# A change to a kernel

A Trainium2 kernel in Tile. Each change is traced through the code before it is run; then its result is given, and at the end why.

## The inputs

From the reference program:

~~~python
D_MODEL = 1024
BATCH = 1
SEQ = 1024
DEPTH = 1
MEM_LEN = 256
EPS = 1e-6
ATTN_HEADS = 8
ATTN_KV_HEADS = 2
ATTN_HEAD_DIM = 64
ATTN_GROUP = ATTN_HEADS // ATTN_KV_HEADS
WINDOW = 128
ATTN_BLOCK = 128
ROPE_THETA = 10000.0
DN_HEADS = 4
DN_HEAD_K = 128
DN_HEAD_V = 128
DN_CONV = 5
DN_CHUNK = 64
N_DIRS = 2
CROSS_HEADS = 4
CROSS_HEAD_DIM = D_MODEL // CROSS_HEADS
D_FF = -(-8 * D_MODEL // (3 * 256)) * 256
ATTN_WIDTH = ATTN_HEADS * ATTN_HEAD_DIM
DN_WIDTH = DN_HEADS * DN_HEAD_V
MIX_WIDTH = ATTN_WIDTH + DN_WIDTH
DN_QKV = DN_HEADS * (2 * DN_HEAD_K + DN_HEAD_V)
IN_SIZES = [ATTN_WIDTH, ATTN_KV_HEADS * ATTN_HEAD_DIM, ATTN_KV_HEADS * ATTN_HEAD_DIM,
            DN_QKV, DN_WIDTH, N_DIRS * DN_HEADS, N_DIRS * DN_HEADS]
IN_COLS = int(np.sum(IN_SIZES))
IN_SPLITS = [int(v) for v in np.cumsum(IN_SIZES)[:-1]]
kernel_name = 'hybrid_swa_gdn_memory_block'
_drawn_inputs = setup_inputs
def setup_inputs(seed: int = 0) -> dict:
    key = jax.random.key(seed)
    ks = jax.random.split(key, 24)
    f32 = jnp.float32
    def dense(k, fan_in, fan_out):
        return jax.random.normal(k, (DEPTH, fan_in, fan_out), f32) * fan_in ** -0.5
    def gain(k, n):
        return 1.0 + 0.02 * jax.random.normal(k, (DEPTH, n), f32)
    x = jax.random.normal(ks[0], (BATCH, SEQ, D_MODEL), f32)
    mem = jax.random.normal(ks[1], (BATCH, MEM_LEN, D_MODEL), f32)
    offsets = jax.random.randint(ks[2], (BATCH, 1), 0, 4096, dtype=jnp.int32)
    positions = jnp.arange(SEQ, dtype=jnp.int32)[None, :] + offsets
    dt = jnp.exp(jax.random.uniform(ks[3], (DEPTH, N_DIRS, DN_HEADS), f32)
                 * (np.log(0.1) - np.log(0.001)) + np.log(0.001))
    return {
        'x': x,
        'mem': mem,
        'positions': positions,
        'g_mix_pre': gain(ks[4], D_MODEL),
        'w_in': dense(ks[5], D_MODEL, IN_COLS),
        'conv_w': jax.random.normal(ks[6], (DEPTH, DN_CONV, DN_QKV), f32) * DN_CONV ** -0.5,
        'a_log': jnp.log(jax.random.uniform(ks[7], (DEPTH, N_DIRS, DN_HEADS), f32, 1.0, 16.0)),
        'dt_bias': dt + jnp.log(-jnp.expm1(-dt)),
        'g_dn_out': gain(ks[8], DN_HEAD_V),
        'attn_sink': 0.5 * jax.random.normal(ks[9], (DEPTH, ATTN_HEADS), f32),
        'w_out': dense(ks[10], MIX_WIDTH, D_MODEL),
        'g_mix_post': gain(ks[11], D_MODEL),
        'g_cross_pre': gain(ks[12], D_MODEL),
        'g_mem': gain(ks[13], D_MODEL),
        'w_cq': dense(ks[14], D_MODEL, D_MODEL),
        'w_ckv': dense(ks[15], D_MODEL, 2 * D_MODEL),
        'w_co': dense(ks[16], D_MODEL, D_MODEL),
        'g_cross_post': gain(ks[17], D_MODEL),
        'g_ffn_pre': gain(ks[18], D_MODEL),
        'w_gate_up': dense(ks[19], D_MODEL, 2 * D_FF),
        'w_down': dense(ks[20], D_FF, D_MODEL),
        'g_ffn_post': gain(ks[21], D_MODEL),
    }
def setup_inputs(seed=0):
    import zlib
    import numpy as np
    out = dict(_drawn_inputs(seed))
    spreads = {}
    factors = {'g_dn_out': 3.718,
     'attn_sink': 8.0,
     'g_mix_post': 3.567,
     'g_cross_pre': 4.563,
     'g_mem': 2.925,
     'g_cross_post': 13.354,
     'g_ffn_pre': 11.726,
     'g_ffn_post': 21.67}
    for name, (base, spread) in spreads.items():
        noise = np.random.default_rng([zlib.crc32(name.encode()), seed]).standard_normal(out[name].shape)
        drawn = base * np.exp(spread * noise) if base else spread * noise
        out[name] = __import__('jax').numpy.asarray(drawn.astype(out[name].dtype))
    for name, factor in factors.items():
        out[name] = (out[name] * factor).astype(out[name].dtype)
    return out
~~~

## The kernel

This version passes the check below. Parts that the changes do not touch are left out, as marked.

~~~python
import math
from contextlib import ExitStack
import numpy as np
import concourse.bass as bass
import concourse.tile as tile
from concourse import mybir
from concourse._compat import with_exitstack
F32 = mybir.dt.float32
F32R = mybir.dt.float32r
I32 = mybir.dt.int32
AF = mybir.ActivationFunctionType
ALU = mybir.AluOpType
AX = mybir.AxisListType
PSUM = bass.MemoryType.PSUM
DRAM = bass.MemoryType.DRAM
P = 128
S = 1024
D = 1024
KT = D // P
NT = S // P
HALF = 512
FF = 2816
EPS = 1e-6
NEG = -1.0e30
AHEAD = 300
ML = 256
EARLY = 4
ORDER_1 = "D0 P0 D1 P1 D2 P2 D3 P3 B0 B1".split()
ORDER_2 = "G0 G1 G2 G3 L0 L1 V A4 A0 A1 W L2 L3 W W A2 A3 W".split()
ORDER_3 = ("M " + "s01 W K " * 5 + "s01 K " * 3 + "s01 V V").split()
_NAMES = ["ident", "mUi", "mLi", "m5", "m6", "band0", "band1", "band2", "mU", "mL", "ones"]
_AT = {n: i * P for i, n in enumerate(_NAMES)}
_ROPE_AT = len(_NAMES) * P
_NCONST = _ROPE_AT + 2
# ... lines 35 to 66 left out
):
# ... lines 68 to 72 left out
        def dump(name, ap):
            pass
    def f32(ap):
        return ap.bitcast(F32)
    def bc(ap, axis, shape):
        return ap.unsqueeze(axis).to_broadcast(list(shape))
    def split(hi, lo, src, scale=None, eng=None):
        if scale is None:
            nc.scalar.copy(hi, src)
            (eng or nc.vector).tensor_tensor(lo, src, f32(hi), ALU.subtract)
        else:
            nc.scalar.activation(hi, src, AF.Identity, scale=scale)
            nc.vector.scalar_tensor_tensor(lo, src, scale, f32(hi), ALU.mult, ALU.subtract)
    def pool(name, bufs, **kw):
        return tc.tile_pool(name=name, bufs=bufs, reuse_waits="tile", **kw)
    cst = ctx.enter_context(pool("cst", 1))
    off = ctx.enter_context(pool("off", 1, side="right"))
    nc.gpsimd.memset(off.tile([P, 8], F32, name="off"), 0.0)
    dram = ctx.enter_context(tc.tile_pool(name="dram", bufs=1, space=DRAM))
    wp = ctx.enter_context(pool("wp", 2))
    def load_w(src, k, n, eng=None, after=None):
        with tc.high_priority(AHEAD):
            raw = wp.tile([P, k, n], F32, tag="wraw", name="wraw")
            with ExitStack() as order_:
                if after:
                    order_.enter_context(tc.issue_after(after.ins))
                nc.sync.dma_start(raw, src.rearrange("(k p) n -> p k n", p=P))
            hi = wp.tile([P, k, n], F32R, tag="whi", name="whi")
            lo = wp.tile([P, k, n], F32R, tag="wlo", name="wlo")
            split(hi, lo, raw, eng=eng)
        return hi, lo
    ident = cst.tile([P, P], F32, name="ident")
    mhalf = cst.tile([P, 16], F32, name="mhalf")
    nc.gpsimd.memset(mhalf, -0.5)
    cols = cst.tile([P, P], F32, name="cols")
# ... lines 108 to 110 left out
    C = sm.tile([P, C1 - C0], F32, name="C")
    mU_r = sm.tile([P, P], F32R, name="mU_r")
    mL_r = sm.tile([P, P], F32R, name="mL_r")
    prm = sm.tile([P, 24], F32, name="prm")
    nega = sm.tile([P, 8], F32, name="nega")
# ... lines 116 to 119 left out
    pcv = ExitStack()
# ... lines 121 to 123 left out
    CE = early.tile([P, 400], F32, name="CE")[:, 0:_NCONST - C1]
    cm = {n: (C[:, a - C0:a - C0 + P] if a < C1 else CE[:, a - C1:a - C1 + P]) for n, a in _AT.items() if n != "ident"}
    rope_f, rope_s = (CE[:, _ROPE_AT - C1 + i:_ROPE_AT - C1 + i + 1] for i in range(2))
    def rstd_of(rs, ss, n, eps):
        w = ss.shape[-1]
        nc.gpsimd.tensor_scalar(rs, ss, n, eps, ALU.mult, ALU.add)
        nc.gpsimd.tensor_tensor(rs, rs, mhalf[:, :w], ALU.pow)
    gain_at = {"cross": 60, "mem": 60 + KT, "ffn": 60 + 2 * KT}
    r0 = 60 + 3 * KT
    def gain(n, k):
        return cols[:, gain_at[n] + k:gain_at[n] + k + 1]
    gdn = cols[:, r0:r0 + 1]
    sink = prm[:, 16:24]
    d_q = dram.tile([512, S], F32, name="d_q")
    d_k = dram.tile([P, S], F32, name="d_k")
    d_v = dram.tile([NT, P, P], F32, name="d_v")
    d_gate = dram.tile([512, S], F32, name="d_gate")
    d_kv = [dram.tile([NT, P, 2, 4, P], F32, name=f"d_kv{g}") for g in range(2)]
    d_pz = [[dram.tile([NT, P, 2, 2, P], F32, name=f"d_pz{g}{d}") for d in range(2)] for g in range(2)]
    d_u = [dram.tile([2, NT, P, P], F32, name=f"d_u{g}") for g in range(2)]
    d_inv = [[dram.tile([2, 2, NT, 4, 32, 32], F32, name=f"d_inv{g}{i}") for i in range(2)] for g in range(2)]
    d_beta = dram.tile([64, P], F32, name="d_beta")
    d_mix = dram.tile([D, S], F32, name="d_mix")
    d_mk = dram.tile([D, ML], F32, name="d_mk")
    d_mv = dram.tile([2, P, D], F32, name="d_mv")
    d_x1 = dram.tile([S, D], F32, name="d_x1")
    d_x2 = dram.tile([S, D], F32, name="d_x2")
# ... lines 151 to 156 left out
    def small():
        return ps.tile([P, 512], F32, tag="ps", name="ps")
    xts = [t1.tile([P, D], F32, tag="xt", name="xt", bufs=6) for _ in range(6)]
    gmix = t1.tile([P, D], F32, tag="gmix", name="gmix", bufs=1)
# ... lines 161 to 167 left out
    for hf in range(2):
        hi = hx.tile([P, KT, HALF], F32R, name=f"hhi{hf}")
        lo = hx.tile([P, KT, HALF], F32R, name=f"hlo{hf}")
        for j in range(4):
            t = 4 * hf + j
            xt = xts[t] if t < 6 else t1.tile([P, D], F32, tag="xt", name="xt", bufs=6)
            if t >= 6:
                nc.sync.dma_start(xt, x[t * P:(t + 1) * P, :])
            junk = t1.tile([P, D], F32, tag="junk", name="junk", bufs=1)
            ss = t1.tile([P, 1], F32, tag="ss", name="ss", bufs=4)
            nc.scalar.activation(junk, xt, AF.Square, accum_out=ss)
            rs = t1.tile([P, 1], F32, tag="rs", name="rs", bufs=4)
# ... lines 180 to 190 left out
    rows = early.tile([P, P], F32, name="rows")
# ... lines 192 to 196 left out
    pt = small()
# ... lines 198 to 208 left out
    def gemm_b(whi, wlo, act, psums, nk=KT):
        for ah, p_ in zip(act, psums):
            for k in range(nk):
                for i, (w, a) in enumerate(((whi, 0), (whi, 1), (wlo, 0))):
                    nc.tensor.matmul(p_, w[:, k, :], ah[a][:, k, :], start=(k == 0 and i == 0),
                                     stop=(k == nk - 1 and i == 2))
    def proj(src_cols, eng=None):
        whi, wlo = load_w(src_cols, KT, P, eng)
        pp = [pg.tile([P, 512], F32, tag="pg", name="pg") for _ in range(2)]
        gemm_b(whi, wlo, hT, pp)
        return pp
# ... lines 220 to 223 left out
    def conv(pp, ci):
        cp = tcv.tile([P, S + 4], F32, tag="cp", name="cp", bufs=2)
        nc.gpsimd.memset(cp[:, 0:2], 0.0)
        nc.gpsimd.memset(cp[:, S + 2:S + 4], 0.0)
        acc = tcv.tile([P, S], F32, tag="acc", name="acc", bufs=3)
# ... lines 229 to 236 left out
    def dcols(i, h):
        return w_in[:, 768 + (4 * i + h) * P:768 + (4 * i + h + 1) * P]
    ws = [load_w(dcols(i, 0), KT, P, after=xload[t]) for i, t in ((1, 1), (0, 3))]
    pps = [[None, None], [None, None]]
    for hf in range(2):
        for i in range(2):
            pps[i][hf] = pg.tile([P, 512], F32, tag="pg", name="pg")
# ... lines 244 to 247 left out
    wab = t1.tile([P, KT, 16], F32, tag="wab", name="wab", bufs=1)
    nc.sync.dma_start(wab, w_in[:, 2816:2832].rearrange("(k p) n -> p k n", p=P))
    wabr = t1.tile([P, KT, P], F32R, tag="wabr", name="wabr", bufs=1)
# ... lines 251 to 253 left out
    abT = t1.tile([32, S], F32, tag="abT", name="abT", bufs=1)
    for hf in range(2):
        pp = pg.tile([P, 512], F32, tag="pg", name="pg")
# ... lines 257 to 261 left out
    pt = small()
# ... lines 263 to 265 left out
    ab = t1.tile([P, NT, 16], F32, tag="ab", name="ab")
# ... lines 267 to 269 left out
    def s64(n):
        return t1.tile([P, NT, 8], F32, tag=n, name=n)
# ... lines 272 to 283 left out
    G = sm.tile([P, 2, 4, NT], F32, name="G")
    beta = sm.tile([P, 2, 4, NT], F32, name="beta")
# ... lines 286 to 292 left out
    ghi = sm.tile([P, 2, 4, NT], F32, name="ghi")
    glo = sm.tile([P, 2, 4, NT], F32, name="glo")
    ghr = t1.tile([P, 2, 4, NT], F32R, tag="ghr", name="ghr")
# ... lines 296 to 298 left out
    pt = small()
    pv = pt[:, 0:192].rearrange("p (s d n) -> p s d n", s=3, d=2)
# ... lines 301 to 304 left out
    EG = sm.tile([P, 3, 2, 4, NT], F32, name="EG")
    pv = pt[:, 0:192].rearrange("p (s d h c) -> p s d h c", s=3, d=2, h=4)
# ... lines 307 to 309 left out
    MAGIC = 12582912.0
# ... lines 311 to 313 left out
    sinT = rt.tile([P, S], F32, name="sinT")
    cosT = rt.tile([P, S], F32, name="cosT")
    for hf in range(2):
        sl = slice(hf * HALF, (hf + 1) * HALF)
        posi = t1.tile([P, HALF], I32, tag="posi", name="posi", bufs=1)
        nc.sync.dma_start(posi, positions[0, sl].partition_broadcast(P))
        ang = t1.tile([P, HALF], F32, tag="ang", name="ang", bufs=1)
        nc.vector.tensor_copy(ang, posi)
        nc.vector.tensor_scalar(ang, ang, rope_f, None, ALU.mult)
        rn = t1.tile([P, HALF], F32, tag="rn", name="rn", bufs=1)
# ... lines 324 to 335 left out
    pt = small()
    nc.tensor.transpose(pt[0:64, 0:P], beta.rearrange("p d h c -> p (d h c)"), ident)
    bT = sm.tile([64, P], F32, name="bT")
    nc.scalar.copy(bT, pt[0:64, 0:P])
    nc.sync.dma_start(d_beta, bT)
    nEG = sm.tile([P, 2, 4, NT], F32, name="nEG")
    nc.vector.tensor_scalar(nEG, EG[:, 0], -1.0, None, ALU.mult)
    dmask = sm.tile([P, 4, 32], F32, name="dmask")
# ... lines 344 to 346 left out
    def together(gens):
        gens = list(gens)
        while gens:
            gens = [g for g in gens if next(g, g) is not g]
    def prep(h, kc, qc, vc):
        g, hh = h // 2, h % 2
        def part(b):
            c4 = slice(4 * b, 4 * b + 4)
            def turned(src):
                p_ = small()
                for j in range(4):
                    o = (4 * b + j) * P
                    nc.tensor.transpose(p_[:, j * P:(j + 1) * P], src[:, o:o + P], ident)
                return p_.rearrange("p (c n) -> p c n", c=4)
            pa = small()
            n = 0
            for d, (mi, ml) in enumerate((("mUi", mL_r), ("mLi", mU_r))):
                for part in (ghi, glo):
                    gm = t2.tile([P, 4, P], F32R, tag="gm", name="gm")
# ... lines 366 to 368 left out
            E = t2.tile([P, 4, P], F32, tag="E", name="E")
            nc.scalar.activation(E, pa.rearrange("p (c n) -> p c n", c=4), AF.Exp)
            kv = t2.tile([P, 4, 4, P], F32, tag="kv", name="kv")
            for src, i, n, e in ((kc, 0, 1.0, EPS), (qc, 3, float(P), P * EPS)):
                yield
                pk = turned(src)
                ss = t2.tile([P, 4], F32, tag="ss4", name="ss4", bufs=4)
                for j in range(4):
                    jk = t2.tile([P, P], F32, tag="jk", name="jk")
                    nc.scalar.activation(jk, pk[:, j, :], AF.Square, accum_out=ss[:, j:j + 1])
                rs = t2.tile([P, 4], F32, tag="rs4", name="rs4", bufs=4)
# ... lines 380 to 390 left out
            for i in (2, 3):
# ... lines 392 to 395 left out
                if i == 2:
                    U = t2.tile([P, 4, P], F32, tag="U", name="U")
                    nc.vector.tensor_tensor(U, p_, E, ALU.mult)
                    nc.sync.dma_start(d_u[g][hh, c4].rearrange("c p n -> p c n"), U)
                else:
                    pc = t2.tile([P, 4, P], F32, tag="pc", name="pc")
                    nc.vector.tensor_tensor(pc, p_, E, ALU.mult)
                    for d, mi in enumerate(("mUi", "mLi")):
                        pm = t2.tile([P, 4, P], F32, tag="pm", name="pm")
# ... lines 405 to 407 left out
    def base_inverse(g):
        V = tb.tile([P, 32, 32], F32, tag="V", name="V", bufs=1)
# ... lines 410 to 413 left out
        bB = tb.tile([P, 32], F32, tag="bB", name="bB", bufs=1)
# ... lines 415 to 417 left out
        A = tb.tile([P, 32, 32], F32, tag="A", name="A", bufs=1)
# ... lines 419 to 423 left out
        tmp = tb.tile([P, 256], F32, tag="tmpb", name="tmpb", bufs=1)
# ... lines 425 to 437 left out
    def levels(h):
        g, hh = h // 2, h % 2
        def blocks(name):
            return tl_.tile([P, NT, 32], F32, tag=name, name=name, bufs=1)
        def fetch(dst, i, d):
            nc.sync.dma_start(dst, d_inv[g][i][d, hh].rearrange("c b r s -> (b r) c s"))
# ... lines 444 to 455 left out
        def part(b):
            c4 = slice(4 * b, 4 * b + 4)
            def wide(name):
                return tl_.tile([P, 4, P], F32, tag=name, name=name, bufs=2)
            L5, L6, D5, D6 = wide("L5"), wide("L6"), wide("D5"), wide("D6")
            Z = [wide("Z0"), wide("Z1")]
# ... lines 462 to 472 left out
            def pair(lt, mv, dd, w):
                yield
                p_ = small()[:, 0:4 * w].rearrange("p (c n) -> p c n", c=4)
                for c in range(4):
                    nc.tensor.matmul(p_[:, c, :], lt[:, c, :], mv[:, c, :], start=True, stop=True)
                bs = tl_.tile([P, 4, 64], F32, tag="bs", name="bs", bufs=2)[:, :, 0:w]
                nc.scalar.copy(bs, p_)
                yield
                p_ = small()[:, 0:4 * w].rearrange("p (c n) -> p c n", c=4)
                for c in range(4):
                    nc.tensor.matmul(p_[:, c, :], dd[:, c, :], bs[:, c, :], start=True, stop=True)
                return p_
            p_ = yield from pair(L5, m5[:, c4, :], D5, 32)
            z5 = tl_.tile([P, 4, 32], F32, tag="z5", name="z5", bufs=2)
# ... lines 487 to 491 left out
            mov6 = tl_.tile([P, 4, 64], F32, tag="mov6", name="mov6", bufs=2)
# ... lines 493 to 502 left out
    def window(n, g):
# ... lines 504 to 508 left out
        kr = tw.tile([P, 384], F32, tag="kr", name="kr", bufs=1)[:, 0:w]
        qr = tw.tile([P, 4, P], F32, tag="qr", name="qr", bufs=1)
# ... lines 511 to 513 left out
        vr = tw.tile([P, 3, 64], F32, tag="vr", name="vr", bufs=1)[:, 0:nb]
        nc.sync.dma_start(vr, d_v[k0:k1, :, 64 * g:64 * g + 64].rearrange("c p e -> p c e"))
        khi = tw.tile([P, 384], F32R, tag="khi", name="khi")[:, 0:w]
        klo = tw.tile([P, 384], F32R, tag="klo", name="klo", bufs=1)[:, 0:w]
        nc.scalar.copy(khi, kr)
        nc.gpsimd.tensor_tensor(klo, kr, f32(khi), ALU.subtract)
        vhi = tw.tile([P, 3, 2, 64], F32R, tag="vhi", name="vhi")[:, 0:nb]
        vlo = tw.tile([P, 3, 2, 64], F32R, tag="vlo", name="vlo")[:, 0:nb]
# ... lines 522 to 524 left out
        qs = tw.tile([P, 4, P], F32R, tag="qs", name="qs")
        nc.scalar.copy(qs, qr)
        nc.gpsimd.tensor_tensor(qs[64:128], qr[64:128], f32(qs[64:128]), ALU.subtract)
        m4 = tw.tile([P, 4], F32, tag="m4", name="m4")
        ssum = tw.tile([P, 4], F32, tag="ssum", name="ssum")
        pr = []
        for hh in range(4):
            pp = pw.tile([P, 512], F32, tag="pw", name="psw")
            for i, kk in enumerate((khi, klo)):
                nc.tensor.matmul(pp[:, 0:w], qs[:, hh, :], kk, start=(i == 0), stop=(i == 1))
            sc = tw.tile([P, 384], F32, tag="sc", name="sc", bufs=8)
# ... lines 536 to 539 left out
        nm = tw.tile([P, 4], F32, tag="nm", name="nm")
# ... lines 541 to 544 left out
        es = tw.tile([P, 4], F32, tag="es", name="es")
# ... lines 546 to 552 left out
        po = pw.tile([P, 4, P], F32, tag="pow", name="pow", bufs=1)
        for j in range(nb):
            pp = pw.tile([P, 512], F32, tag="pw", name="ptw")
            for hh in range(4):
                nc.tensor.transpose(pp[:, hh * P:(hh + 1) * P], pr[hh][:, j * P:(j + 1) * P], ident)
            ph = tw.tile([P, 512], F32R, tag="ph", name="ph")
            pl = tw.tile([P, 512], F32R, tag="pl", name="pl")
# ... lines 560 to 563 left out
        ao = tw.tile([P, 2, P], F32, tag="ao", name="ao", bufs=1)
        nc.scalar.copy(ao[0:64], po[0:64, 0:4:2, :])
        nc.scalar.copy(ao[64:128], po[64:128, 1:4:2, :])
        nc.sync.dma_start(d_mix[g * 256:(g + 1) * 256, tok].rearrange("(k p) t -> p k t", p=P), ao)
    def next_windows():
        for _ in range(2):
            last = wins[-1] if wins else None
            if wins_done[0] < 2 * NT:
                wins.append(window(wins_done[0] % NT, wins_done[0] // NT))
                next(wins[-1])
            wins_done[0] += 1
            if last:
                next(last, None)
    wins, wins_done = [], [0]
    kqv = {0: kqv0}
    def delta_proj(h):
        kqv[h] = kqv.get(h, [])
        for i in (1, 0, 2)[len(kqv[h]):]:
            kqv[h].append(conv(proj(dcols(i, h), nc.gpsimd), 4 * i + h))
    def issue(order, table):
        for o in order:
            table[o[0]](*(int(c) for c in o[1:]))
    issue(ORDER_1, {"D": delta_proj, "P": lambda h: prep(h, *kqv[h]), "B": base_inverse})
    pp_.close()
    pcv.close()
    pss.close()
    pw = p12.enter_context(pool("pw", 2, space=PSUM, side="right"))
    ps = pgs.enter_context(pool("psl", 2, space=PSUM))
    tw = p12.enter_context(pool("tw", 2))
    tl_ = p1.enter_context(pool("tl", 2))
    def attn_proj(ct):
        pp = proj(w_in[:, ct * P:(ct + 1) * P])
        dst = d_q[ct * P:(ct + 1) * P, :] if ct < 4 else d_k
        for hf in range(2):
            sl = slice(hf * HALF, (hf + 1) * HALF)
            rop = trp.tile([P, HALF], F32, tag="rop", name="rop")
            sn = trp.tile([P, HALF], F32, tag="rot", name="sn")
            rot = trp.tile([P, HALF], F32, tag="rot2", name="rot2")
# ... lines 602 to 608 left out
    def value_proj():
        pp = proj(w_in[:, 640:768])
        for hf in range(2):
            vT = trp.tile([P, HALF], F32, tag="rot", name="vT")
            nc.scalar.copy(vT, pp[hf])
            pt = pw.tile([P, 512], F32, tag="pw", name="ptv")
            for j in range(4):
                nc.tensor.transpose(pt[:, j * P:(j + 1) * P], vT[:, j * P:(j + 1) * P], ident)
            vt = trp.tile([P, 4, P], F32, tag="rop", name="vt")
            nc.scalar.copy(vt, pt.rearrange("p (c n) -> p c n", c=4))
            nc.sync.dma_start(d_v[4 * hf:4 * hf + 4].rearrange("c p n -> p c n"), vt)
    def gate_proj(h):
        pp = proj(w_in[:, 2304 + h * P:2304 + (h + 1) * P])
        for hf in range(2):
            gt = trp.tile([P, HALF], F32, tag="rop", name="gt")
            nc.scalar.activation(gt, pp[hf], AF.Silu)
            nc.sync.dma_start(d_gate[h * P:(h + 1) * P, hf * HALF:(hf + 1) * HALF], gt)
    issue(ORDER_2, {"A": attn_proj, "V": value_proj, "G": gate_proj, "L": levels, "W": next_windows})
    dump("d_q", d_q); dump("d_k", d_k); dump("d_gate", d_gate); dump("d_v", d_v)
    p1.close()
    pgs.close()
    p2 = ExitStack()
    pc = p2.enter_context(pool("pc", 5, space=PSUM))
    t3 = p2.enter_context(pool("t3", 2, side="right"))
    def scan(g):
        hs = slice(2 * g, 2 * g + 2)
        QUAD = [P, 2, 2, P]
        DH = [(d, h) for d in range(2) for h in range(2)]
        def tl(name, shape=QUAD, **kw):
            return t3.tile(shape, F32, tag=f"{name}{g}", name=name, **kw)
        def bank():
            return pc.tile(QUAD, F32, tag="pc", name="psc")
        def mm(out, lt, rt):
            for d, h in DH:
                nc.tensor.matmul(out[:, d, h, :], lt[:, d, h, :], rt[:, d, h, :], start=True, stop=True)
        st, first, late = None, [], None
        for step in range(NT):
            last = step == NT - 1
# ... lines 647 to 651 left out
            def eg(i):
                return bc(EG[:, i, :, hs, step], 3, QUAD)
            if step == 0:
                R = kv[:, :, :, 1, :]
            else:
                pk = bank()
                mm(pk, kv[:, :, :, 2, :], st)
                R = kv[:, :, :, 1, :]
                for d, h in DH:
                    nc.vector.scalar_tensor_tensor(R[:, d, h, :], pk[:, d, h, :], nEG[:, d, 2 * g + h, step:step + 1],
                                                   kv[:, d, h, 1, :], ALU.mult, ALU.add)
            yield
            pv = bank()
            mm(pv, pz[:, :, :, 1, :], R)
            if not last:
                vg = tl("vg", bufs=1)
                nc.vector.tensor_tensor(vg, pv, eg(1), ALU.mult)
            vn = tl("vn", bufs=1)
            nc.scalar.copy(vn, pv)
            yield
            S1 = None
            if not last:
                pS = bank()
                mm(pS, kv[:, :, :, 0, :], vg)
                S1 = tl("S")
                if step == 0:
                    nc.vector.tensor_copy(S1, pS)
                else:
                    for d, h in DH:
                        nc.vector.scalar_tensor_tensor(S1[:, d, h, :], st[:, d, h, :], EG[:, 2, d, 2 * g + h, step:step + 1],
                                                       pS[:, d, h, :], ALU.mult, ALU.add)
            yield
            half = step < NT // 2
            o = tl("of", bufs=4) if half else tl("ol")
            po = bank()
            mm(po, pz[:, :, :, 0, :], vn)
            if step == 0:
                nc.scalar.copy(o, po)
            else:
                pq = bank()
                mm(pq, kv[:, :, :, 3, :], st)
                nc.vector.tensor_tensor(o, pq, eg(0), ALU.mult)
                nc.vector.tensor_tensor(o, o, po, ALU.add)
            st = S1
            if late:
                late()
            if half:
                first.append(o)
                yield
                continue
# ... lines 702 to 704 left out
            for d in range(2):
                nc.sync.dma_start(gt[:, d], d_gate[rows_, cs[d] * P:(cs[d] + 1) * P].rearrange("(h p) t -> p h t", p=P))
                eng.tensor_tensor(o[:, d], o[:, d], first[cs[1]][:, 1 - d], ALU.add)
            sq = tl("osq")
            ss = tl("oss", [P, 2, 2])
# ... lines 710 to 712 left out
            rstd_of(rs.rearrange("p d h -> p (d h)"), ss.rearrange("p d h -> p (d h)"), 1.0 / P, EPS)
            eng.tensor_tensor(o, o, bc(rs, 3, QUAD), ALU.mult)
            def late(o=o, sq=sq, gt=gt, cs=cs):
                pt = bank()
                for d, h in DH:
                    nc.tensor.transpose(pt[:, d, h, :], o[:, d, h, :], ident)
                flat = "p d h n -> p (d h n)"
                nc.vector.scalar_tensor_tensor(sq.rearrange(flat), pt.rearrange(flat), gdn, gt.rearrange(flat),
                                               ALU.mult, ALU.mult)
                for d in range(2):
                    nc.sync.dma_start(d_mix[rows_.start + 512:rows_.stop + 512, cs[d] * P:(cs[d] + 1) * P]
                                      .rearrange("(h p) t -> p h t", p=P), sq[:, d])
# ... lines 725 to 727 left out
    mk = p2.enter_context(pool("mk", 1))
    mT = [mk.tile([P, KT, ML], F32R, name=f"mT{i}") for i in range(2)]
    def memory_norm():
        mn = []
        for t in range(2):
            mt = wp.tile([P, D], F32, tag="wraw", name="mt")
            nc.sync.dma_start(mt, mem[t * P:(t + 1) * P, :])
            jk = f32(wp.tile([P, D], F32R, tag="whi", name="mjk"))
            ss = mk.tile([P, 1], F32, tag="mss", name="mss", bufs=2)
            nc.scalar.activation(jk, mt, AF.Square, accum_out=ss)
            rs = mk.tile([P, 1], F32, tag="mrs", name="mrs", bufs=2)
            rstd_of(rs, ss, 1.0 / D, EPS)
            nc.vector.tensor_scalar(mt, mt, rs, None, ALU.mult)
            mn.append(mt)
        for k2 in range(KT // 2):
            pt = pc.tile([P, 2, ML], F32, tag="pc", name="ptm")
            for i in range(2):
                k = 2 * k2 + i
                for j in range(2):
                    nc.tensor.transpose(pt[:, i, j * P:(j + 1) * P], mn[j][:, k * P:(k + 1) * P], ident)
            for i in range(2):
                k = 2 * k2 + i
                split(mT[0][:, k, :], mT[1][:, k, :], pt[:, i], gain("mem", k))
    kv_done = [0, 0]
    def next_keys():
        ct = kv_done[0]
        kv_done[0] += 1
        whi, wlo = load_w(w_ckv[:, ct * P:(ct + 1) * P], KT, P, nc.gpsimd)
        pp = pc.tile([P, 512], F32, tag="pc", name="pck")[:, 0:ML]
        for k in range(KT):
            for i, (w, a) in enumerate(((whi, 0), (whi, 1), (wlo, 0))):
                nc.tensor.matmul(pp, w[:, k, :], mT[a][:, k, :], start=(k == 0 and i == 0), stop=(k == KT - 1 and i == 2))
        cv = mk.tile([P, ML], F32, tag="cv", name="cv", bufs=2)
        nc.scalar.copy(cv, pp)
        nc.sync.dma_start(d_mk[ct * P:(ct + 1) * P, :], cv)
    def next_values():
        ch = kv_done[1]
        kv_done[1] += 1
        pp = [pc.tile([P, 512], F32, tag="pc", name="pcv") for _ in range(2)]
        for kp in range(4):
            whi, wlo = load_w(w_ckv[kp * 256:(kp + 1) * 256, D + ch * 512:D + (ch + 1) * 512], 2, 512)
            for t in range(2):
                for kk in range(2):
                    k = 2 * kp + kk
                    for i, (w, a) in enumerate(((whi, 0), (whi, 1), (wlo, 0))):
                        nc.tensor.matmul(pp[t], mT[a][:, k, t * P:(t + 1) * P], w[:, kk, :], start=(k == 0 and i == 0),
                                         stop=(k == KT - 1 and i == 2))
        for t in range(2):
            vv = mk.tile([P, 512], F32, tag="vv", name="vv", bufs=1)
            nc.scalar.copy(vv, pp[t])
            nc.sync.dma_start(d_mv[t, :, ch * 512:(ch + 1) * 512], vv)
    scans = [scan(g) for g in range(2)]
    def scan_step(pairs):
        for _ in range(4):
            for s_ in pairs:
                next(s_, None)
    issue(ORDER_3, {"s": lambda *gs: scan_step([scans[g] for g in gs]), "W": next_windows, "M": memory_norm,
# ... lines 785 to 787 left out
    dump("d_mix", d_mix)
    p2.close()
    p12.close()
    if stop == 2:
        return
    p3 = ExitStack()
    pg = p3.enter_context(pool("pg3", 4, space=PSUM))
    pn = p3.enter_context(pool("pn3", 2, space=PSUM, side="right"))
    px = p3.enter_context(pool("px3", 2, space=PSUM, side="right"))
    L0 = ExitStack()
    LX = ExitStack()
    opB = LX.enter_context(pool("opB", 1))
    b0, b1, b2 = (f"b{i}" for i in range(3))
    opB_first = [opB.tile([P, KT, HALF], t, tag=n, name=n) for n, t in ((b0, F32R), (b1, F32), (b2, F32R))]
    opB3 = LX.enter_context(pool("opB3", 1))
    opA = LX.enter_context(pool("opA", 1, side="right"))
    places = {"s1": ((opB, b0), (opB3, "b3")), "s2": ((opB, b1), (opB, b2))}
    def operand(pool_, tag):
        if tag in places:
            return [p_.tile([P, KT, HALF], F32R, tag=t, name=t) for p_, t in places[tag]]
        return [pool_.tile([P, KT, HALF], F32R, tag=f"{tag}{i}", name=f"{tag}{i}") for i in range(2)]
    def turn_norm(xn, gname, his, los, pin=False):
        for k in range(KT):
            pt = pn.tile([P, 512], F32, tag="pn", name="ptn")
            for j in range(4):
                t = nc.tensor.transpose(pt[:, j * P:(j + 1) * P], xn[j][:, k * P:(k + 1) * P], ident)
                if pin and k + j == 0:
                    tc.keep_in_program_order(t)
            split(his[:, k, :], los[:, k, :], pt, gain(gname, k))
    def gpost_tile(pool_, g):
        t = pool_.tile([P, D], F32, tag="gpost", name="gpost", bufs=1)
        nc.sync.dma_start(t, g[0].partition_broadcast(P))
        nc.scalar.mul(t, t, math.sqrt(D))
        return t
    XR = 4
    def mid_gemm(tz, act, w, gp, res, dst, hf, between=None):
        zs = [tz.tile([P, D], F32, tag="z", name="z", bufs=4) for _ in range(4)]
        sss = [tz.tile([P, 2], F32, tag="zss", name="zss", bufs=8) for _ in range(4)]
        for ch in range(2):
# ... lines 827 to 829 left out
            pp = [pg.tile([P, 512], F32, tag="pg", name="pmg") for _ in range(4)]
            for kp in range(4):
                whi, wlo = load_w(w[kp * 256:(kp + 1) * 256, cs], 2, 512)
                for t in range(4):
                    tt = slice(t * P, (t + 1) * P)
                    for kk in range(2):
                        k = 2 * kp + kk
                        for i, (w_, a) in enumerate(((whi, 0), (whi, 1), (wlo, 0))):
                            nc.tensor.matmul(pp[t], act[a][:, k, tt], w_[:, kk, :], start=(k == 0 and i == 0),
                                             stop=(k == KT - 1 and i == 2))
# ... lines 840 to 843 left out
        for t in range(4):
            tok = slice(hf * HALF + t * P, hf * HALF + (t + 1) * P)
            z = zs[t]
            xr = tz.tile([P, D], F32, tag="xr", name="xr", bufs=XR)
            nc.sync.dma_start(xr, res[tok, :])
            rs = tz.tile([P, 1], F32, tag="prs", name="prs", bufs=4)
# ... lines 850 to 853 left out
            s2 = tz.tile([P, 1], F32, tag="ps2", name="ps2", bufs=4)
            nc.scalar.activation(xr, z, AF.Square, accum_out=s2)
            r2 = tz.tile([P, 1], F32, tag="pr2", name="pr2", bufs=4)
# ... lines 857 to 862 left out
    kr_ = [kvp.tile([P, KT, ML], F32R, name=f"kr{i}") for i in range(2)]
    vr_ = [kvp.tile([P, 2, D], F32R, name=f"vr{i}") for i in range(2)]
# ... lines 865 to 867 left out
    mxT = [operand(opA, "s0"), [opB_first[0], opB3.tile([P, KT, HALF], F32R, tag="b3", name="b3")]]
    LR = ExitStack()
    raws = [LR.enter_context(pool("raw0", 1, side="right")).tile([P, KT, HALF], F32, name="mraw"), opB_first[1]]
# ... lines 871 to 879 left out
    h2T = [[opB.tile([P, KT, HALF], F32R, tag=b1, name=b1), opB_first[2]]]
# ... lines 881 to 884 left out
    for hl, raw, src in ((kr_, mtp.tile([P, KT, ML], F32, name="mkr"), d_mk.rearrange("(k p) t -> p k t", p=P)),
                         (vr_, mtp.tile([P, 2, D], F32, name="mvr"), d_mv.rearrange("t p n -> p t n"))):
# ... lines 887 to 892 left out
    def cross_q(hf):
        q = operand(opB, ("s1", "s2")[hf])
        for ct in range(KT):
            whi, wlo = load_w(w_cq[:, ct * P:(ct + 1) * P], KT, P, nc.gpsimd)
            pp = [pg.tile([P, 512], F32, tag="pg", name="pcq")]
            gemm_b(whi, wlo, h2T[hf:hf + 1], pp)
            split(q[0][:, ct, :], q[1][:, ct, :], pp[0])
        return q
    def cross_attention(q):
        for h in range(4):
            prs = []
            mxs = tx.tile([P, 4], F32, tag="cmx", name="cmx")
            sums = tx.tile([P, 4], F32, tag="csum", name="csum")
            for tp in range(2):
                pp = px.tile([P, 2, ML], F32, tag="px", name="pcs")
# ... lines 908 to 916 left out
                pr = tx.tile([P, 2, ML], F32, tag="cpr", name="cpr", bufs=4)
# ... lines 918 to 925 left out
            for kt in range(2):
                pt = pn.tile([P, 512], F32, tag="pn", name="pct")
                for t in range(4):
                    nc.tensor.transpose(pt[:, t * P:(t + 1) * P], prs[t // 2][:, t % 2, kt * P:(kt + 1) * P], ident)
                ph = tx.tile([P, 512], F32R, tag="cph", name="cph", bufs=2)
                pl = tx.tile([P, 512], F32R, tag="cpl", name="cpl", bufs=2)
                split(ph, pl, pt)
                pts.append((ph, pl))
            for j in range(2):
                po = px.tile([P, 512], F32, tag="px", name="pco")
# ... lines 936 to 948 left out
    X22 = [opC.tile([P, KT // 2, HALF], F32R, name=f"x22{i}") for i in range(2)]
    L3 = ExitStack()
    tr = L3.enter_context(pool("tr", 1))
    raw = tr.tile([P, KT, HALF], F32, name="xraw")
    tz = L3.enter_context(pool("tz2", 1, side="right"))
    gp = gpost_tile(tz, g_cross_post)
    HK = KT // 2
    def blocks(t):
        return t[:, 0:HK], t[:, HK:KT]
# ... lines 958 to 960 left out
    def turned_k(xn, k):
        pt = pn.tile([P, 512], F32, tag="pn", name="ptn")
        for j in range(4):
            nc.tensor.transpose(pt[:, j * P:(j + 1) * P], xn[j][:, k * P:(k + 1) * P], ident)
        return pt
    for k in range(KT):
        pt = turned_k(xn, k)
# ... lines 968 to 972 left out
    for k in range(HK):
        p0, p1 = turned_k(xn, k), turned_k(xn, k + HK)
        g0, g1 = gain("ffn", k), gain("ffn", k + HK)
        x12, t1, t2_, t3_ = (tr.tile([P, HALF], F32, name=f"r{i}", tag=f"r{i}") for i in range(4))
# ... lines 977 to 987 left out
    NF = FF // P
    NB = NF // 2
    d_a = {n: dram.tile([NB, P, HALF], F32, name=f"d_a{n}") for n in ("11", "12", "22", "s1", "s2", "s3", "s4")}
    d_m1 = dram.tile([2 * EARLY, P, HALF], F32, name="d_m1")
    def product(out_, w, xx, start=True):
        for k in range(HK):
            for i, (a, b_) in enumerate(((0, 0), (0, 1), (1, 0))):
                nc.tensor.matmul(out_, w[a][:, k, :], xx[b_][:, k, :], start=(start and k == 0 and i == 0),
                                 stop=(k == HK - 1 and i == 2), skip_group_check=not start)
    LP = ExitStack()
    te = LP.enter_context(pool("te", 2))
    for e in range(EARLY):
        f = 2 * e
        sg = te.tile([P, 512], F32, tag="sg", name="sg0")
        w, A = [], []
        for i, c0 in enumerate((f * P, FF + f * P)):
            whi, wlo = load_w(w_gate_up[:, c0:c0 + P], KT, P)
            w.append(((whi[:, 0:HK], wlo[:, 0:HK]), (whi[:, HK:], wlo[:, HK:])))
            A.append(pg.tile([P, 512], F32, tag="pg", name="pA0"))
            product(A[i], w[i][0], X11)
            a1 = te.tile([P, 512], F32, tag="m1", name="m1")
# ... lines 1009 to 1020 left out
    def bank(name):
        return pg.tile([P, 512], F32, tag="pg", name=name)
    LA = ExitStack()
    tg = LA.enter_context(pool("tg", 2))
    ws = LA.enter_context(pool("ws", 2, side="right"))
    def pair_weights(c0, early):
        with tc.high_priority(AHEAD):
            raws = []
            for i in range(2):
                raws.append(wp.tile([P, KT, P], F32, tag="wraw", name="wraw"))
                load = nc.sync.dma_start(raws[i], w_gate_up[:, c0 + i * P:c0 + (i + 1) * P].rearrange("(k p) n -> p k n", p=P))
            a_, b_ = raws
            s = [ws.tile([P, HK, P], F32, tag="sr", name="sr", bufs=3) for _ in range(4)]
            hl = {i: [ws.tile([P, HK, P], F32R, tag=f"s{i}{c}", name=f"s{i}{c}") for c in "hl"] for i in (1, 0, 2, 3)}
# ... lines 1035 to 1041 left out
            if not early:
                ahi = wp.tile([P, KT, P], F32R, tag="whi", name="whi")
                alo = wp.tile([P, KT, P], F32R, tag="wlo", name="wlo")
                split(ahi, alo, a_, eng=nc.gpsimd)
                W1 = (ahi[:, 0:HK], alo[:, 0:HK]), (ahi[:, HK:], alo[:, HK:])
            W22 = [tg.tile([P, HK, P], F32R, tag=n, name=n) for n in ("bhi", "blo")]
            split(*W22, b_[:, HK:])
        return W1, W22, [hl[i] for i in range(4)], load
    def quarter(i, act, row, hf, x_, p_):
# ... lines 1051 to 1057 left out
        if x_ is not None:
            up = tg.tile([P, HALF], F32, tag="up", name="up")
# ... lines 1060 to 1064 left out
    def put(stores, after=None):
        for dst, t in stores:
            with ExitStack() as order_:
                if after:
                    order_.enter_context(tc.issue_after(after.ins))
                nc.sync.dma_start(dst, t)
    for f in range(0, NF, 2):
# ... lines 1072 to 1074 left out
        act = {(r, hf): tg.tile([P, HALF], F32, tag=f"act{r}{hf}", name=f"act{r}{hf}", bufs=1)
# ... lines 1076 to 1079 left out
        for i, (W1, W22, (S1, S2, S3, S4), _) in enumerate(wts):
            a1, v, u = (tg.tile([P, 512], F32, tag=n, name=n, bufs=b_) for n, b_ in (("a1", 1), ("v", 2), ("u", 1)))
            A = None
            if early:
                nc.sync.dma_start(a1, d_m1[f + i])
            else:
                A = bank("pA")
                product(A, W1[0], X11)
                nc.scalar.copy(a1, A)
            B_, D_, E_ = (bank(n) for n in ("pB", "pD", "pE"))
# ... lines 1090 to 1096 left out
        for i, (W1, W22, (S1, S2, S3, S4), _) in enumerate(wts):
# ... lines 1098 to 1107 left out
        s1, s2 = (tg.tile([P, HALF], F32, tag="sa", name="sa") for _ in range(2))
# ... lines 1109 to 1111 left out
        s4 = tg.tile([P, HALF], F32, tag="up", name="s4")
# ... lines 1113 to 1120 left out
    LB = ExitStack()
# ... lines 1122 to 1125 left out
    BLOCK = [P, NB, 512]
    b11 = kz.tile(BLOCK, F32, tag="b11", name="b11")
    def weight_part():
        return kz.tile([P, 512], F32R, tag="dhl", name="dhl", bufs=12)
    dhl = [weight_part() for _ in range(2)]
    b12, b21, b22 = (keep.tile(BLOCK, F32, tag=n, name=n) for n in ("b12", "b21", "b22"))
    zz = keep.tile([P, 4, D], F32, name="zz")
    za, zv = (keep.tile([P, 4, 512], F32, name=n) for n in ("za", "zv"))
    sq = keep.tile([P, 2, NT], F32, name="sq")
    groups = [(k, min(2, NB - k)) for k in range(0, NB, 2)]
    def fetch(dst, r, ch, k, n):
        return nc.sync.dma_start(dst[:, k:k + n], wv[:, k:k + n, r, ch * 512:(ch + 1) * 512])
    def block_product(banks, a_name, b_, first=True, last=True, where=None, extra=None, then=None):
        for k0, n in groups:
            with tc.high_priority(AHEAD):
                ar = wp.tile([P, 2, 512], F32, tag="wraw", name="araw")
# ... lines 1142 to 1145 left out
                ah, al = [wp.tile([P, 2, 512], F32R, tag=t, name=t) for t in ("whi", "wlo")]
# ... lines 1147 to 1161 left out
    def ahead(loads):
        def then(k0, n, load):
            for dst, r, ch, i in loads[k0 // 2]:
                with tc.issue_after(load.ins):
                    fetch(dst, r, ch, *groups[i])
        return then
    def sub(o_, a, b_):
        nc.vector.tensor_tensor(o_, a, b_, ALU.subtract)
    def sq_of(src, t, ch):
        jk = tp_.tile([P, 512], F32, tag="jk", name="jk", bufs=1)
        nc.scalar.activation(jk, src, AF.Square, accum_out=sq[:, ch, t:t + 1])
    def residual(t, after=None):
        xr = tp_.tile([P, D], F32, tag="xrf", name="xrf")
        with tc.issue_after((after or late).ins):
            nc.sync.dma_start(xr, d_x2[t * P:(t + 1) * P, :])
        return xr
    def rstd_at(t):
        rs = tp_.tile([P, 1], F32, tag="frs", name="frs")
        nc.gpsimd.tensor_scalar(rs, sq[:, 1, t:t + 1], sq[:, 0, t:t + 1], D * EPS, ALU.add, ALU.add)
        nc.gpsimd.tensor_tensor(rs, rs, mhalf[:, 0:1], ALU.pow)
        return rs
    A = [bank("pdA") for _ in range(4)]
# ... lines 1184 to 1193 left out
    D_ = [bank("pdD") for _ in range(4)]
    def sums(k):
        sub(b12[:, k], b22[:, k], b12[:, k])
        sub(b22[:, k], b22[:, k], b11[:, k])
    block_product(D_, "s4", b22, extra=sums)
    X = [bank("pdX") for _ in range(4)]
# ... lines 1200 to 1207 left out
    def first_half(t):
        xr = residual(t)
        rs = rstd_at(t)
        z = zz[:, t]
        nc.vector.tensor_tensor(z[:, 512:], z[:, 512:], gp[:, 512:], ALU.mult)
        nc.vector.scalar_tensor_tensor(z, z, rs, xr, ALU.mult, ALU.add)
        nc.sync.dma_start(out[t * P:(t + 1) * P, :], z)
    t4h = keep.tile(BLOCK, F32R, tag="b22", name="t4h")
    t4l = kz.tile(BLOCK, F32R, tag="b11", name="t4l")
    def split_t4(k):
        split(t4h[:, k], t4l[:, k], b21[:, k])
        if k in (4, 8):
            first_half(k // 4 - 1)
# ... lines 1221 to 1224 left out
    for t in range(4):
        tt = slice(t * P, (t + 1) * P)
        for k0, n in ((0, 6), (6, 5)):
            with tc.high_priority(AHEAD):
                ar = wp.tile([P, KT, P], F32, tag="wraw", name="atr")[:, 0:n]
                nc.sync.dma_start(ar, d_a["22"][k0:k0 + n, :, tt].rearrange("f p n -> p f n"))
                ah, al = [wp.tile([P, KT, P], F32R, tag=g, name=g)[:, 0:n] for g in ("whi", "wlo")]
# ... lines 1232 to 1250 left out
_INS = ['x', 'mem', 'positions', 'g_mix_pre', 'w_in', 'conv_w', 'a_log', 'dt_bias', 'g_dn_out', 'attn_sink',
        'w_out', 'g_mix_post', 'g_cross_pre', 'g_mem', 'w_cq', 'w_ckv', 'w_co', 'g_cross_post',
        'g_ffn_pre', 'w_gate_up', 'w_down', 'g_ffn_post']
_OUTS = [((1, 1024, 1024), 'float32')]
def kernel(**inputs):
# ... lines 1256 to 1262 left out
    for name in _INS + ['consts']:
        a = host_constants() if name == 'consts' else _np.ascontiguousarray(inputs[name])
        arrays[f"in_{name}_dram"] = a
        args.append(nc.dram_tensor(f"in_{name}_dram", a.shape, _mybir.dt.from_np(a.dtype), kind="ExternalInput").ap())
    for i, (shape, dtype) in enumerate(_OUTS):
        dt = _mybir.dt.from_np(_np.dtype(dtype))
        args.append(nc.dram_tensor(f"out_{i}_dram", shape, dt, kind="ExternalOutput").ap())
# ... lines 1270 to 1275 left out
~~~

## The check

Each version is built for the chip and then run in the instruction-level simulator with its race detector on. The run must end, and the outputs must be finite and agree with the reference within bounds. A version can fail by a data race, a semaphore race, a deadlock, NaN or inf, wrong values, a read of memory that it has not written, or a refusal by the build. The simulator fills memory that was never written with NaN and refuses most reads of bytes that still belong to an earlier tile. Tile gives a tile its slot at its first write; tiles of one tag take their slots in the order in which the code first writes them, while other ready work may be reordered; a deadlock over slots is found when the kernel is built.

## Change 1, to the kernel above

~~~diff
--- before.py
+++ after.py
@@ -27,7 +27,7 @@
 EARLY = 4
 ORDER_1 = "D0 P0 D1 P1 D2 P2 D3 P3 B0 B1".split()
 ORDER_2 = "G0 G1 G2 G3 L0 L1 V A4 A0 A1 W L2 L3 W W A2 A3 W".split()
-ORDER_3 = ("M " + "s01 W K " * 5 + "s01 K " * 3 + "s01 V V").split()
+ORDER_3 = ("M s0 K K A " + "s01 W K " * 5 + "s01 K s01 s1 V V").split()
 _NAMES = ["ident", "mUi", "mLi", "m5", "m6", "band0", "band1", "band2", "mU", "mL", "ones"]
 _AT = {n: i * P for i, n in enumerate(_NAMES)}
 _ROPE_AT = len(_NAMES) * P
@@ -628,16 +628,22 @@
     p1.close()
     pgs.close()
     p2 = ExitStack()
-    pc = p2.enter_context(pool("pc", 5, space=PSUM))
-    t3 = p2.enter_context(pool("t3", 2, side="right"))
+    pcs = [p2.enter_context(pool(f"pc{i}", n, space=PSUM)) for i, n in enumerate((3, 2))]
+    t3s = [p2.enter_context(pool("t30", 2, side="right"))]
+    mk = p2.enter_context(pool("mk", 1, side="right"))
+    t3s.append(p2.enter_context(pool("t31", 2, side="right")))
+    turn = {"all": [0, 1, 0, 1, 0], "first": [0], "n": 0, "of": "first"}
+    def bank(shape, name):
+        of = turn[turn["of"]]
+        i = of[turn["n"] % len(of)]
+        turn["n"] += 1
+        return pcs[i].tile(shape, F32, tag="pc", name=name)
     def scan(g):
         hs = slice(2 * g, 2 * g + 2)
         QUAD = [P, 2, 2, P]
         DH = [(d, h) for d in range(2) for h in range(2)]
         def tl(name, shape=QUAD, **kw):
-            return t3.tile(shape, F32, tag=f"{name}{g}", name=name, **kw)
-        def bank():
-            return pc.tile(QUAD, F32, tag="pc", name="psc")
+            return t3s[g].tile(shape, F32, tag=f"{name}{g}", name=name, **kw)
         def mm(out, lt, rt):
             for d, h in DH:
                 nc.tensor.matmul(out[:, d, h, :], lt[:, d, h, :], rt[:, d, h, :], start=True, stop=True)
@@ -654,14 +660,14 @@
             if step == 0:
                 R = kv[:, :, :, 1, :]
             else:
-                pk = bank()
+                pk = bank(QUAD, "psc")
                 mm(pk, kv[:, :, :, 2, :], st)
                 R = kv[:, :, :, 1, :]
                 for d, h in DH:
                     nc.vector.scalar_tensor_tensor(R[:, d, h, :], pk[:, d, h, :], nEG[:, d, 2 * g + h, step:step + 1],
                                                    kv[:, d, h, 1, :], ALU.mult, ALU.add)
             yield
-            pv = bank()
+            pv = bank(QUAD, "psc")
             mm(pv, pz[:, :, :, 1, :], R)
             if not last:
                 vg = tl("vg", bufs=1)
@@ -671,7 +677,7 @@
             yield
             S1 = None
             if not last:
-                pS = bank()
+                pS = bank(QUAD, "psc")
                 mm(pS, kv[:, :, :, 0, :], vg)
                 S1 = tl("S")
                 if step == 0:
@@ -683,12 +689,12 @@
             yield
             half = step < NT // 2
             o = tl("of", bufs=4) if half else tl("ol")
-            po = bank()
+            po = bank(QUAD, "psc")
             mm(po, pz[:, :, :, 0, :], vn)
             if step == 0:
                 nc.scalar.copy(o, po)
             else:
-                pq = bank()
+                pq = bank(QUAD, "psc")
                 mm(pq, kv[:, :, :, 3, :], st)
                 nc.vector.tensor_tensor(o, pq, eg(0), ALU.mult)
                 nc.vector.tensor_tensor(o, o, po, ALU.add)
@@ -713,7 +719,7 @@
             rstd_of(rs.rearrange("p d h -> p (d h)"), ss.rearrange("p d h -> p (d h)"), 1.0 / P, EPS)
             eng.tensor_tensor(o, o, bc(rs, 3, QUAD), ALU.mult)
             def late(o=o, sq=sq, gt=gt, cs=cs):
-                pt = bank()
+                pt = bank(QUAD, "psc")
                 for d, h in DH:
                     nc.tensor.transpose(pt[:, d, h, :], o[:, d, h, :], ident)
                 flat = "p d h n -> p (d h n)"
@@ -725,7 +731,6 @@
             yield
         late()
         yield
-    mk = p2.enter_context(pool("mk", 1))
     mT = [mk.tile([P, KT, ML], F32R, name=f"mT{i}") for i in range(2)]
     def memory_norm():
         mn = []
@@ -740,7 +745,7 @@
             nc.vector.tensor_scalar(mt, mt, rs, None, ALU.mult)
             mn.append(mt)
         for k2 in range(KT // 2):
-            pt = pc.tile([P, 2, ML], F32, tag="pc", name="ptm")
+            pt = bank([P, 2, ML], "ptm")
             for i in range(2):
                 k = 2 * k2 + i
                 for j in range(2):
@@ -753,7 +758,7 @@
         ct = kv_done[0]
         kv_done[0] += 1
         whi, wlo = load_w(w_ckv[:, ct * P:(ct + 1) * P], KT, P, nc.gpsimd)
-        pp = pc.tile([P, 512], F32, tag="pc", name="pck")[:, 0:ML]
+        pp = bank([P, 512], "pck")[:, 0:ML]
         for k in range(KT):
             for i, (w, a) in enumerate(((whi, 0), (whi, 1), (wlo, 0))):
                 nc.tensor.matmul(pp, w[:, k, :], mT[a][:, k, :], start=(k == 0 and i == 0), stop=(k == KT - 1 and i == 2))
@@ -763,7 +768,7 @@
     def next_values():
         ch = kv_done[1]
         kv_done[1] += 1
-        pp = [pc.tile([P, 512], F32, tag="pc", name="pcv") for _ in range(2)]
+        pp = [bank([P, 512], "pcv") for _ in range(2)]
         for kp in range(4):
             whi, wlo = load_w(w_ckv[kp * 256:(kp + 1) * 256, D + ch * 512:D + (ch + 1) * 512], 2, 512)
             for t in range(2):
@@ -781,7 +786,9 @@
         for _ in range(4):
             for s_ in pairs:
                 next(s_, None)
-    issue(ORDER_3, {"s": lambda *gs: scan_step([scans[g] for g in gs]), "W": next_windows, "M": memory_norm,
+    def all_banks():
+        turn.update(of="all", n=0)
+    issue(ORDER_3, {"A": all_banks, "s": lambda *gs: scan_step([scans[g] for g in gs]), "W": next_windows, "M": memory_norm,
                     "K": next_keys, "V": next_values})
     dump("d_pz", d_pz[0] + d_pz[1])
     dump("d_kv", d_kv)
~~~

### Trace

1. The diff, hunk by hunk.
 - `ORDER_3` becomes `M s0 K K A`, then `s01 W K` five times, then `s01 K s01 s1 V V`. It alters how many times the scan generators are driven, and in what order the scan generators, windows, keys and values are driven.
 - PSUM pool `pc` (5 banks) becomes `pc0` (3) and `pc1` (2). SBUF pool `t3` becomes `t30` and `t31`, and `mk` moves between them on the right side. `turn` and a shared `bank(shape, name)` are new.
 - Inside `scan`, `tl` uses `t3s[g]`, the local `bank()` goes, and six calls take `bank(QUAD, "psc")`, one of them in `late`.
 - The left-side `mk` line is removed.
 - `ptm`, `pck` and `pcv` take their PSUM tiles from `bank`.
 - `all_banks` is added under letter `A`; it sets `of="all"` and `n=0`.

2. PSUM bank count. Each tile is [P, 2, 2, 128] F32, [P, 2, 256] F32 or [P, 512] F32: 512 words, or 2048 bytes, one bank. 3 + 2 = 5 banks, as 5 before. `pw` keeps 2 buffers of `pw` plus 1 of `pow`, which makes 8. The Trainium skill's PSUM page gives 8 banks per partition, so the split fits.

3. Choice of pool. While `of` is "first" the list is `[0]`, so `memory_norm`, the first trip of scan 0 and two keys use pool 0 alone, 3 slots. After `A`, n = 0 and the picks run 0, 1, 0, 1, 0, 0, 1, and so on. Can a mutual wait over slots arise? In a scan trip `po` and `pq` are the only two of its banks held together; `o` is computed from `pq`, then `po` is added. Neither read needs a later bank. With pool 0 alone, `pq` is not asked for at step 0, and a key needs one slot. A `pcv` pair takes two consecutive picks: at worst both in pool 0, which has 3 slots, and each is released by `nc.scalar.copy(vv, pp[t])` with no later bank involved. No cycle shows in the printed lines.

4. SBUF pools. `tl` keeps its tags `f"{name}{g}"`, so the tiles of g = 0 sit in `t30` and those of g = 1 in `t31`, with the same buffer counts. The `mk` tiles keep their shapes and only change side. The growth is nil in sum, and the full total cannot be formed from the printed lines. The pools nest in the order they are entered and `p2.close()` unwinds them together.

5. Names. `mk` is entered before `mT` is made. The later `def bank(name)` of the feed-forward part rebinds the name `bank` that the scans close over. Does any scan still run then? `issue(ORDER_3, ...)` is finished long before, and nothing afterwards calls `next` on `scans`. That closes. The left-out lines of `scan` may hold further uses of `t3`; they are not judged.

6. Keys, values, windows. K before: 5 + 3 = 8. K after: 2 + 5 + 1 = 8, so `ct` is 0 to 7 and all of `d_mk` is written. V is 2 in both. W: 4 in `ORDER_2` bring `wins_done` to 8; four more bring it to 16; the fifth finds `wins_done[0] < 2 * NT` false and runs `next(last, None)` on the last window. All 16 windows finish, as before.

7. Scan trips. `scan_step` performs 4 `next` calls per letter group. Rounds before: 5 + 3 + 1 = 9 for each generator, 36 calls. Rounds after, scan 0: `s0`, five `s01`, `s01`, `s01`, which is 8, so 32 calls. Scan 1: five `s01`, `s01`, `s01`, `s1`, also 8, so 32 calls. Is one round spare?

8. Yields in one trip of `scan`. One after R, one after `vn`, one after `S1`, and a fourth either at `first.append(o)` followed by `yield` and `continue`, or at the end of a second-half trip. Eight trips make 32 yields. After the loop the diff's context shows `late()` and then `yield`. Those are the last lines of `scan`, directly before the removed `mk` line.
 - Call 1 runs to the first yield of step 0.
 - Call 4 ends step 0 at the yield after `first.append(o)`.
 - Call 20 ends step 4, with a `late` defined for step 4 and not yet run.
 - In step 5, `if late: late()` runs the one of step 4; in step 7, call 32 runs the one of step 6, then defines the `late` of step 7 and stops at the yield.
 - Call 33 would leave the loop and execute `late()` for step 7. With 32 calls it is never made; with 36 it was.
 An unseen yield in the left-out lines of the loop would only need more calls, so it could not rescue this.

9. Could something else drive the generators after `issue`? The context after it is `"K": next_keys, "V": next_values})`, then the two `dump` lines, then `dump("d_mix", d_mix)` and `p2.close()`. In the printed path `dump` is `pass`. The three left-out lines 785 to 787 are exactly those context lines. Nothing flushes the scans.

10. What the missing call writes. `late` transposes `o` into PSUM, forms `sq`, and stores it with `nc.sync.dma_start(d_mix[rows_.start + 512:rows_.stop + 512, cs[d] * P:(cs[d] + 1) * P]...`. It is the only printed writer of rows from 512 on; `window` stores to rows `g * 256` to `(g + 1) * 256`, that is 0 to 511. Each call covers two token blocks. The definition of `cs` is left out; `first[cs[1]]` at step 4 has only indices 0 to 3 available, which fits blocks 7 - step. At step 7 the blocks would be 7 and 0. Whatever the exact pair, four second-half calls per g were made to cover eight blocks, and now three are made, covering six at most. So two blocks of 128 columns of the DeltaNet half of `d_mix` stay unwritten, for both g.

11. Who reads them. `d_mix` is `dram.tile([D, S])`, the mixed activations. `mraw` is [P, KT, HALF], 8 × 128 = 1024 rows by 512 tokens, and with `opB_first[1]` both halves of 1024 tokens are taken. The load itself is left out, but the shapes hold all of the mixture, and the output projection `mid_gemm` has no other source for it. A DRAM tile not written holds the simulator's NaN. Nothing in the diff writes or clears it.

12. Weighing. Banks, pool sides, key, value and window counts all close. The fault is in the schedule string: each scan is driven 32 times and needs 33, so the last `late()` never runs. It is independent of scheduling and certain. The build has no printed reason to refuse. The first thing met is the load of `d_mix` columns that no instruction has written; NaN would follow into the output if that read were let through. The forecast is a read of memory never written, with NaN as the second form the same fault could take.

Verdict before the run: it reads memory that it has not written, or goes out of bounds (chance of passing: 3 in 100).

### Result

The version produced NaN or inf.

~~~text
NonfiniteError: d_mix_113 has 32768 nan elements, 25%
~~~

## Trying a fix

Steps 7 to 10 found this: 32 calls per scan, where the last `late()` needs a 33rd. The message's 32768 NaN elements in `d_mix` equal 256 rows by 128 columns, one g's one token block; 25% is likely of a 256-row by 512-token load. One more `s01` supplies the calls.

~~~diff
--- before.py
+++ after.py
@@ -28,5 +28,5 @@
 ORDER_1 = "D0 P0 D1 P1 D2 P2 D3 P3 B0 B1".split()
 ORDER_2 = "G0 G1 G2 G3 L0 L1 V A4 A0 A1 W L2 L3 W W A2 A3 W".split()
-ORDER_3 = ("M s0 K K A " + "s01 W K " * 5 + "s01 K s01 s1 V V").split()
+ORDER_3 = ("M s0 K K A " + "s01 W K " * 5 + "s01 K s01 s01 s1 V V").split()
 _NAMES = ["ident", "mUi", "mLi", "m5", "m6", "band0", "band1", "band2", "mU", "mL", "ones"]
 _AT = {n: i * P for i, n in enumerate(_NAMES)}
~~~

Scan 0 now gets 1 + 5 + 1 + 2 = 9 rounds and scan 1 gets 5 + 1 + 2 + 1 = 9, so each has 36 calls and runs its final `late()`. Keys stay at 8, values at 2, windows at 16. The two added `late` banks shift later pool picks, but `pcv` still holds at most two of three slots. The build and the run up to the load already held; a fault hidden beyond that load is the remaining risk. Chance of passing: 90 in 100.

The patched version passed the check.

The run confirms that one more `s01` round clears the NaN; it was not run on a chip. It does not settle the 256-row by 512-token load, which the try rightly marks as likely over left-out lines. The patch cures the fault and gives up none of the change: the pools, the early `s0` and letter `A` stay. A loop after `issue(ORDER_3, ...)` that drains `scans` would serve too.

## Why change 1 failed

The code gives the rule: a generator runs only as far as it is called, so work placed after its loop needs a call beyond the last yield of the loop. Before the change the schedule string gave every scan three calls to spare, and `next(s_, None)` let the surplus pass. A chip would be harmed: those blocks would hold whatever DRAM had.

The trace in hindsight. The cause in the trace is right, and step 8 decided it. The form was only half foreseen: step 12 put a read of memory never written first and NaN second, and the check reported NaN.

The counts in steps 6, 7 and 8 recompute. Step 10 inferred `cs` and step 11 the load from left-out lines; the message shows NaN in `d_mix`, which settles that the data is read or checked there, not the load's shape. The patched version's pass also settles, for the simulator, the bank and pool doubts of steps 2 to 4, since the repair changes only the string.

To carry over. When a schedule string that drives generators is rearranged, count the `next` calls each generator receives against its yields, including work placed after its loop, and check that the last deferred store is reached.
